# Rebalancing the low-part split of the mixture-of-experts weight tiles between the Vector and GpSimd engines, with its semaphore counts

A Trainium2 kernel in raw Bass, reviewed for correctness before it was run.

## The reference

~~~python
import math
import jax
import jax.numpy as jnp
from jax import lax
import numpy as np
D_MODEL = 1024
BATCH = 1
SEQ = 512
DEPTH = 2
HEAD_DIM = 64
ATTN_HQ = 8
ATTN_HKV = 2
ATTN_GROUP = ATTN_HQ // ATTN_HKV
WINDOW = 128
ATTN_BLOCK = 128
ROT_DIM = HEAD_DIM // 4
ROPE_THETA = 500000.0
DN_H = 4
DN_DK = 64
DN_DV = 64
DN_CONV = 4
DN_CHUNK = 64
CV_GROUPS = 4
CV_C = CV_GROUPS * HEAD_DIM
CV_K = 31
ATTN_QW = ATTN_HQ * HEAD_DIM
ATTN_KVW = ATTN_HKV * HEAD_DIM
DN_KW = DN_H * DN_DK
DN_VW = DN_H * DN_DV
D_MIX = ATTN_QW + DN_VW + CV_C
IN_SIZES = (ATTN_QW, ATTN_KVW, ATTN_KVW, DN_KW, DN_KW, DN_VW, DN_H, DN_H, DN_VW, 2 * CV_C)
N_IN = ATTN_QW + 2 * ATTN_KVW + 2 * DN_KW + 2 * DN_VW + 2 * DN_H + 2 * CV_C
D_FF = 2816
N_EXPERTS = 8
TOP_K = 2
D_FF_EXPERT = 1024
N_DENSE = (DEPTH + 1) // 2
N_MOE = DEPTH // 2
EPS = 1e-6
kernel_name = 'hymba_style_swa_deltanet_conformer_moe_adaln'
def rmsnorm(x, g):
    xf = x.astype(jnp.float32)
    y = xf * lax.rsqrt(jnp.mean(xf * xf, axis=-1, keepdims=True) + EPS)
    return (y * g.astype(jnp.float32)).astype(x.dtype)
def layernorm(x, g, b):
    xf = x.astype(jnp.float32)
    mu = jnp.mean(xf, axis=-1, keepdims=True)
    xc = xf - mu
    y = xc * lax.rsqrt(jnp.mean(xc * xc, axis=-1, keepdims=True) + EPS)
    return (y * g.astype(jnp.float32) + b.astype(jnp.float32)).astype(x.dtype)
def l2norm(x):
    return x * lax.rsqrt(jnp.sum(x * x, axis=-1, keepdims=True) + EPS)
def causal_dwconv(x, w):
    K, C = w.shape
    return lax.conv_general_dilated(x, w[:, None, :].astype(x.dtype), window_strides=(1,), padding=[(K - 1, 0)],
                                    dimension_numbers=('NWC', 'WIO', 'NWC'), feature_group_count=C)
def partial_rope(x, cos, sin):
    half = ROT_DIM // 2
    x1 = x[..., :half].astype(jnp.float32)
    x2 = x[..., half:ROT_DIM].astype(jnp.float32)
    r1 = (x1 * cos - x2 * sin).astype(x.dtype)
    r2 = (x2 * cos + x1 * sin).astype(x.dtype)
    return jnp.concatenate([r1, r2, x[..., ROT_DIM:]], axis=-1)
def swa_attention(q, k, v, sinks):
    B, S = q.shape[0], q.shape[1]
    NB = S // ATTN_BLOCK
    qb = q.reshape(B, NB, ATTN_BLOCK, ATTN_HKV, ATTN_GROUP, HEAD_DIM)
    def band(t):
        tp = jnp.pad(t, ((0, 0), (ATTN_BLOCK, 0), (0, 0), (0, 0)))
        tb = tp.reshape(B, NB + 1, ATTN_BLOCK, ATTN_HKV, HEAD_DIM)
        return jnp.concatenate([tb[:, :-1], tb[:, 1:]], axis=2)
    kb, vb = band(k), band(v)
    s = jnp.einsum('bnqhgd,bnkhd->bnhgqk', qb, kb, preferred_element_type=jnp.float32) * (HEAD_DIM ** -0.5)
    qi = jnp.arange(ATTN_BLOCK)[:, None]
    kj = jnp.arange(2 * ATTN_BLOCK)[None, :]
    diff = qi + ATTN_BLOCK - kj
    band_ok = (diff >= 0) & (diff < WINDOW)
    key_pos = jnp.arange(NB)[:, None] * ATTN_BLOCK - ATTN_BLOCK + kj
    valid = band_ok[None] & (key_pos >= 0)[:, None, :]
    s = jnp.where(valid[None, :, None, None], s, -jnp.inf)
    sink = sinks.astype(jnp.float32).reshape(1, 1, ATTN_HKV, ATTN_GROUP, 1, 1)
    m = jnp.maximum(jnp.max(s, axis=-1, keepdims=True), sink)
    p = jnp.exp(s - m)
    p = p / (jnp.sum(p, axis=-1, keepdims=True) + jnp.exp(sink - m))
    o = jnp.einsum('bnhgqk,bnkhd->bnqhgd', p.astype(v.dtype), vb)
    return o.reshape(B, S, ATTN_QW)
def gated_delta_rule(q, k, v, g, beta):
    B, S, H, DK = q.shape
    DV = v.shape[-1]
    C = DN_CHUNK
    N = S // C
    q = q * (DK ** -0.5)
    def chunk(t):
        return t.reshape(B, N, C, H, t.shape[-1]).transpose(0, 3, 1, 2, 4)
    qc, kc, vc = chunk(q), chunk(k), chunk(v)
    gc = jnp.cumsum(g.reshape(B, N, C, H).transpose(0, 3, 1, 2), axis=-1)
    bc = beta.reshape(B, N, C, H).transpose(0, 3, 1, 2)
    tril_incl = jnp.tril(jnp.ones((C, C), dtype=bool))
    strict = jnp.tril(jnp.ones((C, C), dtype=bool), -1)
    decay = jnp.exp(jnp.where(tril_incl, gc[..., :, None] - gc[..., None, :], -jnp.inf))
    kbeta = kc * bc[..., None]
    L = jnp.where(strict, jnp.einsum('bhnid,bhnjd->bhnij', kbeta, kc) * decay, 0.0)
    eye = jnp.eye(C, dtype=jnp.float32)
    T = lax.linalg.triangular_solve(eye + L, jnp.broadcast_to(eye, L.shape), left_side=True, lower=True,
                                    unit_diagonal=True)
    u = jnp.einsum('bhnij,bhnjd->bhnid', T, vc * bc[..., None])
    w = jnp.einsum('bhnij,bhnjd->bhnid', T, kbeta * jnp.exp(gc)[..., None])
    a_intra = jnp.einsum('bhnid,bhnjd->bhnij', qc, kc) * decay
    qg = qc * jnp.exp(gc)[..., None]
    kg = kc * jnp.exp(gc[..., -1:] - gc)[..., None]
    glast = jnp.exp(gc[..., -1])
    def step(state, inp):
        q_i, k_i, u_i, w_i, a_i, gl = inp
        v_new = u_i - jnp.einsum('bhck,bhkv->bhcv', w_i, state)
        o = jnp.einsum('bhck,bhkv->bhcv', q_i, state) + jnp.einsum('bhij,bhjv->bhiv', a_i, v_new)
        state = state * gl[..., None, None] + jnp.einsum('bhck,bhcv->bhkv', k_i, v_new)
        return state, o
    xs = tuple(jnp.moveaxis(t, 2, 0) for t in (qg, kg, u, w, a_intra, glast))
    s0 = jnp.zeros((B, H, DK, DV), jnp.float32)
    _, o = lax.scan(step, s0, xs)
    o = jnp.moveaxis(o, 0, 2).transpose(0, 2, 3, 1, 4)
    return o.reshape(B, S, H, DV)
def token_mixer(h, cos, sin, w_in, sinks, dn_conv_w, dn_a_log, dn_dt_bias, dn_norm_g,
                cv_dw_w, cv_dw_b, cv_ln_g, cv_ln_b, w_out):
    B, S, _ = h.shape
    f32 = jnp.float32
    proj = h @ w_in
    idx = np.cumsum(IN_SIZES)[:-1].tolist()
    aq, ak, av, dq, dk, dv, db, da, dz, cv = jnp.split(proj, idx, axis=-1)
    q = partial_rope(aq.reshape(B, S, ATTN_HQ, HEAD_DIM), cos, sin)
    k = partial_rope(ak.reshape(B, S, ATTN_HKV, HEAD_DIM), cos, sin)
    v = av.reshape(B, S, ATTN_HKV, HEAD_DIM)
    y_attn = swa_attention(q, k, v, sinks)
    qkv = jax.nn.silu(causal_dwconv(jnp.concatenate([dq, dk, dv], axis=-1), dn_conv_w))
    dq, dk, dv = jnp.split(qkv, [DN_KW, 2 * DN_KW], axis=-1)
    qd = l2norm(dq.reshape(B, S, DN_H, DN_DK).astype(f32))
    kd = l2norm(dk.reshape(B, S, DN_H, DN_DK).astype(f32))
    vd = dv.reshape(B, S, DN_H, DN_DV).astype(f32)
    beta = jax.nn.sigmoid(db.astype(f32))
    g = -jnp.exp(dn_a_log.astype(f32)) * jax.nn.softplus(da.astype(f32) + dn_dt_bias.astype(f32))
    o = gated_delta_rule(qd, kd, vd, g, beta)
    o = o * lax.rsqrt(jnp.mean(o * o, axis=-1, keepdims=True) + EPS) * dn_norm_g.astype(f32)
    o = o * jax.nn.silu(dz.reshape(B, S, DN_H, DN_DV).astype(f32))
    y_dn = o.reshape(B, S, DN_VW).astype(h.dtype)
    ca, cb = jnp.split(cv, 2, axis=-1)
    u = ca * jax.nn.sigmoid(cb)
    u = causal_dwconv(u, cv_dw_w) + cv_dw_b
    y_cv = jax.nn.silu(layernorm(u, cv_ln_g, cv_ln_b))
    return jnp.concatenate([y_attn, y_dn, y_cv], axis=-1) @ w_out
def swiglu(h, w_gate, w_up, w_down):
    return (jax.nn.silu(h @ w_gate) * (h @ w_up)) @ w_down
def moe_ffn(h, router_w, router_b, w_gate, w_up, w_down):
    B, S, D = h.shape
    t = h.reshape(B * S, D)
    logits = (t @ router_w).astype(jnp.float32) + router_b.astype(jnp.float32)
    top_v, top_i = lax.top_k(logits, TOP_K)
    top_p = jax.nn.softmax(top_v, axis=-1)
    combine = jnp.sum(jax.nn.one_hot(top_i, N_EXPERTS, dtype=jnp.float32) * top_p[..., None], axis=1)
    out = jnp.zeros_like(t)
    for e in range(N_EXPERTS):
        out = out + combine[:, e:e + 1].astype(t.dtype) * swiglu(t, w_gate[e], w_up[e], w_down[e])
    return out.reshape(B, S, D)
def modulate(x, g, shift, scale):
    return rmsnorm(x, g) * (1.0 + scale[:, None, :]) + shift[:, None, :]
def setup_inputs(seed: int = 0) -> dict:
    key = jax.random.key(seed)
    ks = jax.random.split(key, 32)
    f32 = jnp.float32
    def nrm(k, shape, s):
        return jax.random.normal(k, shape, f32) * s
    def gain(k, shape):
        return 1.0 + 0.02 * jax.random.normal(k, shape, f32)
    dt = jnp.exp(jax.random.uniform(ks[10], (DEPTH, DN_H), f32, math.log(1e-3), math.log(1e-1)))
    return {
        'x': nrm(ks[0], (BATCH, SEQ, D_MODEL), 1.0),
        'c': nrm(ks[1], (BATCH, D_MODEL), 1.0),
        'positions': jnp.broadcast_to(jnp.arange(SEQ, dtype=jnp.int32), (BATCH, SEQ)),
        'ada_w': nrm(ks[2], (DEPTH, 2, D_MODEL, 3 * D_MODEL), D_MODEL ** -0.5),
        'ada_b': nrm(ks[3], (DEPTH, 2, 3 * D_MODEL), 0.01),
        'norm_mix_g': gain(ks[4], (DEPTH, D_MODEL)),
        'norm_ffn_g': gain(ks[5], (DEPTH, D_MODEL)),
        'w_in': nrm(ks[6], (DEPTH, D_MODEL, N_IN), D_MODEL ** -0.5),
        'attn_sinks': nrm(ks[7], (DEPTH, ATTN_HQ), 0.5),
        'dn_conv_w': nrm(ks[8], (DEPTH, DN_CONV, 2 * DN_KW + DN_VW), DN_CONV ** -0.5),
        'dn_a_log': jnp.log(jax.random.uniform(ks[9], (DEPTH, DN_H), f32, 1.0, 16.0)),
        'dn_dt_bias': jnp.log(jnp.expm1(dt)),
        'dn_norm_g': gain(ks[11], (DEPTH, DN_DV)),
        'cv_dw_w': nrm(ks[12], (DEPTH, CV_K, CV_C), CV_K ** -0.5),
        'cv_dw_b': nrm(ks[13], (DEPTH, CV_C), 0.01),
        'cv_ln_g': gain(ks[14], (DEPTH, CV_C)),
        'cv_ln_b': nrm(ks[15], (DEPTH, CV_C), 0.01),
        'w_out': nrm(ks[16], (DEPTH, D_MIX, D_MODEL), D_MIX ** -0.5),
        'ffn_w_gate': nrm(ks[17], (N_DENSE, D_MODEL, D_FF), D_MODEL ** -0.5),
        'ffn_w_up': nrm(ks[18], (N_DENSE, D_MODEL, D_FF), D_MODEL ** -0.5),
        'ffn_w_down': nrm(ks[19], (N_DENSE, D_FF, D_MODEL), D_FF ** -0.5),
        'router_w': nrm(ks[20], (N_MOE, D_MODEL, N_EXPERTS), D_MODEL ** -0.5),
        'router_b': nrm(ks[21], (N_MOE, N_EXPERTS), 0.01),
        'moe_w_gate': nrm(ks[22], (N_MOE, N_EXPERTS, D_MODEL, D_FF_EXPERT), D_MODEL ** -0.5),
        'moe_w_up': nrm(ks[23], (N_MOE, N_EXPERTS, D_MODEL, D_FF_EXPERT), D_MODEL ** -0.5),
        'moe_w_down': nrm(ks[24], (N_MOE, N_EXPERTS, D_FF_EXPERT, D_MODEL), D_FF_EXPERT ** -0.5),
        'final_norm_g': gain(ks[25], (D_MODEL,)),
    }
def reference(x, c, positions, ada_w, ada_b, norm_mix_g, norm_ffn_g, w_in, attn_sinks, dn_conv_w, dn_a_log,
              dn_dt_bias, dn_norm_g, cv_dw_w, cv_dw_b, cv_ln_g, cv_ln_b, w_out, ffn_w_gate, ffn_w_up, ffn_w_down,
              router_w, router_b, moe_w_gate, moe_w_up, moe_w_down, final_norm_g):
    inv_freq = ROPE_THETA ** (-jnp.arange(0, ROT_DIM, 2, dtype=jnp.float32) / ROT_DIM)
    ang = positions.astype(jnp.float32)[..., None] * inv_freq
    cos = jnp.cos(ang)[:, :, None, :]
    sin = jnp.sin(ang)[:, :, None, :]
    c_act = jax.nn.silu(c)
    for l in range(DEPTH):
        mod = jnp.einsum('bd,kde->kbe', c_act, ada_w[l]) + ada_b[l][:, None, :]
        sh1, sc1, gt1 = jnp.split(mod[0], 3, axis=-1)
        sh2, sc2, gt2 = jnp.split(mod[1], 3, axis=-1)
        h = modulate(x, norm_mix_g[l], sh1, sc1)
        y = token_mixer(h, cos, sin, w_in[l], attn_sinks[l], dn_conv_w[l], dn_a_log[l], dn_dt_bias[l],
                        dn_norm_g[l], cv_dw_w[l], cv_dw_b[l], cv_ln_g[l], cv_ln_b[l], w_out[l])
        x = x + gt1[:, None, :] * y
        h = modulate(x, norm_ffn_g[l], sh2, sc2)
        if l % 2 == 0:
            j = l // 2
            f = swiglu(h, ffn_w_gate[j], ffn_w_up[j], ffn_w_down[j])
        else:
            j = l // 2
            f = moe_ffn(h, router_w[j], router_b[j], moe_w_gate[j], moe_w_up[j], moe_w_down[j])
        x = x + gt2[:, None, :] * f
    return rmsnorm(x, final_norm_g)
_drawn_inputs = setup_inputs
def setup_inputs(seed=0):
    import zlib
    import numpy as np
    out = dict(_drawn_inputs(seed))
    spreads = {}
    factors = {'attn_sinks': 24.516,
     'dn_norm_g': 14.619,
     'cv_dw_b': 5.292,
     'cv_ln_g': 8.277,
     'cv_ln_b': 36.106,
     'router_b': 32.625,
     'final_norm_g': 22.041,
     'norm_ffn_g': 3.161}
    for name, (base, spread) in spreads.items():
        noise = np.random.default_rng([zlib.crc32(name.encode()), seed]).standard_normal(out[name].shape)
        drawn = base * np.exp(spread * noise) if base else spread * noise
        out[name] = jnp.asarray(drawn.astype(out[name].dtype))
    for name, factor in factors.items():
        out[name] = (out[name] * factor).astype(out[name].dtype)
    return out
~~~

## The kernel before

This version passed the check below.

Parts that the change does not touch are left out, as marked.

~~~python
import numpy as np
import concourse.bass as bass
from concourse import mybir
from contextlib import ExitStack
F32 = mybir.dt.float32
F32R = mybir.dt.float32r
I32 = mybir.dt.int32
ALU = mybir.AluOpType
ACT = mybir.ActivationFunctionType
AX = mybir.AxisListType
P = 128
D = 1024
S = 512
DC = D // P
DEPTH = 2
HD = 64
HQ, HKV = 8, 2
ROT = HD // 4
DN_CONV, DN_CHUNK = 4, 64
NCH = S // DN_CHUNK
NU = 2 * NCH
CV_K = 31
D_FF = 2816
FC = D_FF // P
NE = 8
FE = 1024 // P
N_IN_TILES = 18
EPS = 1e-6
NEG = -1.0e30
Q0, K0, V0, DQ, DK, DV, DZ, CA, CB = 0, 4, 5, 6, 8, 10, 12, 14, 16
C_COLS = {}
# ... lines 32 to 38 left out
N_CONST = _at
P_COLS = {}
# ... lines 41 to 47 left out
N_PAR = _at
T_IN = [0, 70 + 16]
T_OUT = [18, 70 + 16 + 18]
T_GU0 = 26
T_DN0 = 70
T_MOE = 70 + 16 + 26
NB = 2 * S // P + NE - 1
NT = 24
NUN = NT // 2
UNITS = [("g", 0, 0), ("g", 0, 4), ("u", 0, 0), ("u", 0, 4), ("g", 1, 0), ("g", 1, 4), ("u", 1, 0), ("u", 1, 4),
         ("d", 0, 0), ("d", 1, 0), ("d", 0, 4), ("d", 1, 4)]
KD = FC // 2
U_IN = [1, 1 + 9 + 4 + 22 + 4]
U_OUT = [1 + 9, U_IN[1] + 9]
U_GU0 = U_OUT[0] + 4
U_DN0 = U_GU0 + 22
U_MOE = U_OUT[1] + 4
X_USES = [1, U_GU0, U_IN[1], U_MOE]
def constants():
# ... lines 67 to 94 left out
    put("reset", np.tile((np.arange(S) % 64 != 0) * 1.0, (P, 1)))
# ... lines 96 to 109 left out
    put("rank", np.tile(8.0 - np.arange(8), (P, 1)))
    put("before", (p[:, None] < p[None, :]) * 1.0)
    put("iota", np.tile(p * 1.0, (P, 1)))
    put("part", p[:, None] * 1.0)
    put("blocks", np.tile(np.repeat(np.arange(16.0), 8), (P, 1)))
    return c
def trunk(nc, xT, consts, params, pos, ada, w8, w11, wm, outT):
    ctx = ExitStack()
    with ctx:
        def sb(name, shape, dt=F32, stack=ctx):
            return stack.enter_context(nc.sbuf_tensor(name, [P] + shape, dt))
        sems = {}
        def sem(name):
            if name not in sems:
                sems[name] = ctx.enter_context(nc.semaphore(name))
            return sems[name]
        cst = sb("cst", [N_CONST])
        par = sb("par", [N_PAR])
# ... lines 128 to 137 left out
        sinb = sb("sinb", [S])
        rstd = sb("rstd", [S])
        with ExitStack() as room:
            scr = sb("scr", [17 * 1024], stack=room)
            proj = sb("proj", [N_IN_TILES, S], stack=room)
        with ExitStack() as room:
            adar = sb("adar", [4, DC * 256], stack=room)
            posi = sb("posi", [S], I32, stack=room)
            ang = sb("ang", [4, S], stack=room)
            cact = sb("cact", [DC], stack=room)
            adac = sb("adac", [4, 256], stack=room)
        with ExitStack() as room:
            ghi = sb("ghi", [FC, S], F32R, stack=room)
            glo = sb("glo", [FC, S], F32R, stack=room)
            sg = sb("sg", [S], stack=room)
            gt = sb("gt", [S], stack=room)
        with ExitStack() as room:
            rawm = sb("rawm", [3, 4 * S], stack=room)
            whm = sb("whm", [4, 2 * S], F32R, stack=room)
            wlm = sb("wlm", [4, 2 * S], F32R, stack=room)
            xgh = sb("xgh", [DC, P], F32R, stack=room)
            xgl = sb("xgl", [DC, P], F32R, stack=room)
            hih = sb("hih", [FE, P], F32R, stack=room)
            hil = sb("hil", [FE, P], F32R, stack=room)
            yh = sb("yh", [D], F32R, stack=room)
            yl = sb("yl", [D], F32R, stack=room)
            sgm = sb("sgm", [2, S], stack=room)
            tm = sb("tm", [2, S], stack=room)
            bc = sb("bc", [4, S], stack=room)
            G = sb("G", [4, P], F32R, stack=room)
            SC = sb("SC", [S], F32R, stack=room)
            junk = sb("junk", [S], stack=room)
            logit = sb("logit", [8 * 32], stack=room)
            rt = sb("rt", [96], stack=room)
            ebi = sb("ebi", [16], I32, stack=room)
        def rawm_tile(t):
            return rawm[:, t // 2 % 3, (t % 2) * 1024:(t % 2) * 1024 + 1024]
        def lo_counts(t):
            return (t + 1) - (t + 1) // 3, (t + 1) // 3
        h = scr[:, 0:DC * S].rearrange("p (c s) -> p c s", c=DC)
        ps = ctx.enter_context(nc.psum_tensor("ps", [P, 8, 512], F32))
        def C(name, rows=P):
            lo, hi = C_COLS[name]
            return cst[0:rows, lo:hi]
        def PR(name, n=0, w=1, rows=P):
            lo, _ = P_COLS[name]
            return par[0:rows, lo + n:lo + n + w]
        def unit(n, w=1):
            return scr[:, n * 1024:(n + w) * 1024]
        def cmp(ap):
            return ap.rearrange("p (u j) -> p u j", u=NU)
        def bdv(ap):
            return ap.rearrange("p (u a j) -> p u a j", u=NU, a=2)
        def lhs(ap, u):
            return ap[:, u * P:(u + 1) * P]
        def two(b):
            return ps[:, b:b + 2, :].rearrange("p b (u j) -> p (b u) j", j=64)
        def over2(ap):
            return ap.unsqueeze(2).broadcast_to([P, NU, 2, 64])
        def mask4(m):
            return m.rearrange("p (a j) -> p a j", a=2).unsqueeze(1).broadcast_to([P, NU, 2, 64])
        def col(ap16):
            return ap16.unsqueeze(2).broadcast_to([P, NU, 64])
        QA, KA, VA, GCJ, BJ, ET, LT, AT, VB = (unit(n) for n in (0, 1, 2, 3, 4, 5, 6, 7, 8))
        KBD, VBD, KBG, KG = unit(9, 2), unit(11, 2), unit(13, 2), unit(15, 2)
        TT, TC = unit(3), unit(4)
        MT, TTBD, XBD = unit(9, 2), unit(11, 2), unit(1, 2)
        UC, WBD = unit(5), unit(13, 2)
        ST, STBD = unit(3)[:, 0:128], unit(3)[:, 256:512]
        VN, VNBD = unit(4)[:, 0:128], unit(4)[:, 256:512]
        gcI, bI, egl, t16, sI, kgI = (small[:, n * 16:n * 16 + 16] for n in range(6))
        mx, negm, esk, den, rden, rsum = ([small[:, 96 + 48 * a + 8 * n:104 + 48 * a + 8 * n] for a in range(2)]
                                          for n in range(6))
        SM = [unit(3 + 2 * a, 2).rearrange("p (h k) -> p h k", h=8) for a in range(2)]
        EX = [unit(7 + 2 * a, 2).rearrange("p (h k) -> p h k", h=8) for a in range(2)]
        PT = unit(11).rearrange("p (c k q) -> p c k q", c=4, k=2)
        VTOK = unit(12)[:, 0:512].rearrange("p (n d) -> p n d", n=4)
        CTMP = unit(12)[:, 512:1024]
        ROTT = unit(13, 3)[:, 0:5 * S].rearrange("p (c s) -> p c s", c=5)
        BA = unit(16)[0:8, 0:512]
        BROW = unit(14)[0:8, 512:1024]
        GROW = unit(15)[0:8, 0:512]
        GTMP = unit(15)[0:8, 512:1024]
        DCONV_STEPS = 6 * (2 * DN_CONV - 1)
        block = ctx.enter_context(nc.Block())
        @block.sync
        def _(sp):
            sp.dma_start(cst[:], consts).then_inc(sem("inputs_in"), 16)
            sp.dma_start(par[:], params).then_inc(sem("inputs_in"), 16)
            sp.dma_start(x[:], xT.rearrange("(c p) s -> p c s", p=P)).then_inc(sem("inputs_in"), 16)
            sp.dma_start(posi[:], pos.partition_broadcast(P)).then_inc(sem("inputs_in"), 16)
            def load_ada(i, j, first=False):
                if not first:
                    sp.wait_ge(sem("ada_acc"), 4 * i + j - 3)
                sp.dma_start(adar[:, j, :], ada[bass.ds(4 * i + j, 1), :, :].rearrange("a p n -> p (a n)"))\
                    .then_inc(sem(f"ada_in{j}"), 16)
            for j in range(4):
                load_ada(0, j, True)
            for j in range(2):
                sp.dma_start(raw[:, j, 0:DC * P], w8[j, :, :]).then_inc(sem(f"tile_in{j}"), 16)
            with sp.Fori(1, 12) as i:
                for j in range(4):
                    load_ada(i, j)
            def load_tile(src, n, slot, g, width):
                sp.wait_ge(sem("lo_ready"), g - 1)
                sp.dma_start(raw[:, slot, 0:width], src[bass.ds(n, 1), :, :].rearrange("a p n -> p (a n)"))\
                    .then_inc(sem(f"tile_in{slot}"), 16)
            with sp.Fori(1, T_DN0 // 2) as i:
                for j in range(2):
                    load_tile(w8, 2 * i + j, j, 2 * i + j, DC * P)
            with sp.Fori(0, 8) as i:
                for j in range(2):
                    load_tile(w11, 2 * i + j, j, 2 * i + j + T_DN0, KD * P)
            with sp.Fori(0, (T_MOE + 2 - T_DN0 - 16) // 2) as i:
                for j in range(2):
                    load_tile(w8, 2 * i + j + T_DN0, j, 2 * i + j + T_DN0 + 16, DC * P)
            sp.wait_ge(sem("htok_lo"), 4)
            def load_unit(b, expert, u, first=False):
                at = expert * NUN + u
                if not isinstance(at, int):
                    at = sp.snap(at, min_val=0, max_val=NE * NUN - 1)
                if not first:
                    back, t = (0, 2 * (u - 3) + 1) if u >= 3 else (1, 2 * (u + NUN - 3) + 1)
                    nd, npool = lo_counts(t)
                    split = 16 * (b - back) + nd
                    sp.wait_ge(sem("lom_dve"), split)
                    sp.wait_ge(sem("lom_pool"), split)
                sp.dma_start(rawm[:, u % 3, :], wm[bass.ds(at, 1), :, :].rearrange("a p n -> p (a n)"))\
                    .then_inc(sem(f"unit_in{u % 3}"), 16)
            sp.wait_ge(sem("eb_ready"), 1)
            first = sp.value_load(ebi[0:1, 0:1], min_val=0, max_val=NE - 1)
            for u in range(NUN):
                load_unit(0, first, u, u < 3)
            with sp.Fori(1, NB) as b:
                expert = sp.value_load(ebi[0:1, bass.ds(b, 1)], min_val=0, max_val=NE - 1)
                for u in range(NUN):
                    load_unit(b, expert, u)
            for u in range(2):
                load_unit(NB, 0, u)
            sp.wait_ge(sem("out_ready"), DC)
            sp.dma_start(outT.rearrange("(c p) s -> p c s", p=P), h).then_inc(sem("stored"), 16)
            sp.wait_ge(sem("stored"), 16)
        @block.gpsimd
        def _(pool):
            for name in ("bank_free0", "bank_free1", "glo_ready"):
                pool.sem_inc(sem(name), 1)
            pool.sem_inc(sem("tilem_done"), 4)
            pool.sem_inc(sem("xm_done"), DC)
            steps = 0
            for layer in range(DEPTH):
                for j in range(2):
                    pool.wait_ge(sem(f"bank_free{j}"), U_IN[layer] + 9)
                pool.wait_ge(sem("ba_copied"), layer + 1)
                pool.wait_ge(sem("h_ready"), 16 * layer + 8)
                for n in range(6):
                    o = unit(0, 3)[:, n * S:(n + 1) * S]
                    src = proj[:, DQ + n, :]
                    for d in range(DN_CONV):
                        w = PR("dconv", (layer * 6 + n) * 4 + DN_CONV - 1 - d)
                        if d == 0:
                            pool.tensor_scalar(o, src, w, None, ALU.mult).then_inc(sem("dconv_step"), 1)
                        else:
                            pool.tensor_scalar(CTMP[:, d:], src[:, :S - d], w, None, ALU.mult).then_inc(sem("dconv_step"), 1)
                            pool.wait_ge(sem("dconv_step"), steps + 1)
                            pool.tensor_tensor(o[:, d:], o[:, d:], CTMP[:, d:], ALU.add).then_inc(sem("dconv_step"), 1)
                            steps += 1
                        steps += 1
                        pool.wait_ge(sem("dconv_step"), steps)
            def low(b, t):
                pool.wait_ge(sem("him_ready"), NT * b + t + 1)
                pool.tensor_tensor(wlm[:, t % 4, :], rawm_tile(t), whm[:, t % 4, :].bitcast(F32), ALU.subtract)\
                    .then_inc(sem("lom_pool"), 2)
            with pool.Fori(0, NB) as b:
                for t in range(2, NT, 3):
                    low(b, t)
            low(NB, 2)
        @block.tensor
        def _(pe):
            pe.wait_ge(sem("inputs_in"), 64)
            with pe.Fori(0, 12) as i:
                for j in range(4):
                    pe.wait_ge(sem("ada_acc"), 4 * i + j + 1)
                    for m in range(2):
                        ins = pe.matmul(ps[:, 7, bass.ds(8 * i + 2 * j + m, 1)], adac[:, j, m * P:m * P + P],
                                        C("ones")[:, 0:1], start=True, stop=True)
                    ins.then_inc(sem("ada_used"), 1)
            def squares(s):
                pe.wait_ge(sem("sq_ready"), s + 1)
                for k in range(DC):
                    ins = pe.matmul(ps[:, 2, :], C("ones"), h[:, k, :], start=(k == 0), stop=(k == DC - 1))
                ins.then_inc(sem("ssum_ready"), 1)
            def tile(g, slot, b, rhs_hi, rhs_lo, k0, kn, start, stop):
                pe.wait_ge(sem("lo_ready"), g + 1)
                n = 0
                for k in range(kn):
                    w_hi = whi[:, slot, k * P:(k + 1) * P]
                    w_lo = wlo[:, slot, k * P:(k + 1) * P]
                    for a, r in ((w_hi, rhs_hi), (w_hi, rhs_lo), (w_lo, rhs_hi)):
                        ins = pe.matmul(ps[:, b, :], a, r[:, k0 + k, :], start=(start and n == 0),
                                        stop=(stop and n == 3 * kn - 1))
                        n += 1
                ins.then_inc(sem("tile_done"), 1)
            def pairs(iters, g0, u0, rhs_hi, rhs_lo, base=0, ubase=0, hidden=None):
                with pe.Fori(0, iters) as i:
                    for j in range(2):
                        if hidden is not None and j == 0:
                            pe.wait_ge(sem("glo_ready"), hidden)
                        pe.wait_ge(sem(f"bank_free{j}"), u0 + ubase + i)
                        tile(g0 + base + 2 * i + j, j, j, rhs_hi, rhs_lo, 0, DC, True, True)
            def h_ready(s):
                pe.wait_ge(sem("h_ready"), 8 * s + 8)
            for layer in range(DEPTH):
# ... lines 350 to 493 left out
                else:
# ... lines 495 to 529 left out
                            ins.then_inc(sem("gather_done"), 1)
                    def scatter(chunks, b):
                        for n in chunks:
                            if n >= 4:
                                pe.wait_ge(sem("xm_done"), DC * b + DC + n - 3)
                            pe.matmul(ps[:, 4 + n % 4, :], yh[:, n * P:(n + 1) * P], SC[:], start=True, stop=False)
                            pe.matmul(ps[:, 4 + n % 4, :], yl[:, n * P:(n + 1) * P], SC[:], start=False, stop=True)\
                                .then_inc(sem("scatter_done"), 1)
                    def turn(b, half):
                        pe.wait_ge(sem("tm_ready"), 2 * b + half + 1)
                        for q in range(4):
                            ins = pe.transpose(ps[:, 4 + half, q * P:(q + 1) * P], tm[:, half, q * P:(q + 1) * P], C("ident"))
                        ins.then_inc(sem("turn_done"), 1)
                    pe.wait_ge(sem("htok_lo"), 4)
                    gather(0)
                    with pe.Fori(0, NB) as b:
                        for t in range(NT):
                            what, half, k0 = UNITS[t // 2]
                            k0 += 2 * (t % 2)
                            if t == 0:
                                pe.wait_ge(sem("xgh_ready"), b + 1)
                                pe.wait_ge(sem("xgl_ready"), b + 1)
                            if t == 4:
                                pe.wait_ge(sem("y_ready"), b + 1)
                                pe.wait_ge(sem("SC_ready"), b + 1)
                                scatter(range(0, 4), b)
                            if t == 8:
                                scatter(range(4, 8), b)
                            if t == 12:
                                pe.wait_ge(sem("xm_done"), DC * b + 2 * DC)
                                turn(b, 0)
                            if t == 16:
                                pe.wait_ge(sem("hil_ready"), 2 * b + 1)
                            if t == 20:
                                turn(b, 1)
                                gather(b + 1)
                                pe.wait_ge(sem("hil_ready"), 2 * b + 2)
                            nd, npool = lo_counts(t)
                            if t % 3 == 2:
                                pe.wait_ge(sem("lom_pool"), 16 * b + 2 * npool)
                            else:
                                pe.wait_ge(sem("lom_dve"), 16 * b + nd)
                            bank = {"g": 2 * half, "u": 2 * half + 1, "d": 6 + half}[what]
                            ah, al = (hih, hil) if what == "d" else (xgh, xgl)
                            for q in range(2):
                                k = k0 + q
                                w_hi = whm[:, t % 4, q * S:(q + 1) * S]
                                w_lo = wlm[:, t % 4, q * S:(q + 1) * S]
                                pe.matmul(ps[:, bank, :], ah[:, k, :], w_hi, start=(k == 0), stop=False)
                                pe.matmul(ps[:, bank, :], ah[:, k, :], w_lo, start=False, stop=False)
                                ins = pe.matmul(ps[:, bank, :], al[:, k, :], w_hi, start=False, stop=(k == DC - 1))
                            ins.then_inc(sem("tilem_done"), 1)
                    pe.wait_ge(sem("y_ready"), NB + 1)
                    pe.wait_ge(sem("SC_ready"), NB + 1)
                    scatter(range(DC), NB)
            squares(4)
        @block.scalar
        def _(act):
            count = {}
            def mark(ins, name, n=1):
                count[name] = count.get(name, 0) + n
                ins.then_inc(sem(name), 1)
                act.wait_ge(sem(name), count[name])
            def split(slot, g, use, width=DC * P):
                act.wait_ge(sem(f"tile_in{slot}"), use)
                if not (isinstance(g, int) and g < 2):
                    act.wait_ge(sem("tile_done"), g - 1)
                act.activation(whi[:, slot, 0:width], raw[:, slot, 0:width], ACT.Copy).then_inc(sem("hi_ready"), 1)
            def use_of(g_half):
                return 16 * g_half + 16
            def norm(s):
                if s == 4:
                    act.wait_ge(sem("xm_done"), DC * (NB + 2))
                    act.wait_ge(sem("lom_pool"), 16 * NB + 2)
                    act.wait_ge(sem("lom_dve"), 16 * NB + 3)
                elif s:
                    for j in range(2):
                        act.wait_ge(sem(f"bank_free{j}"), X_USES[s])
                act.activation(h, x[:], ACT.Square).then_inc(sem("sq_ready"), 1)
                act.wait_ge(sem("ssum_ready"), s + 1)
                act.activation(rstd[:], ps[:, 2, :], ACT.Sqrt, scale=1.0 / D, bias=C("eps")).then_inc(sem("rms_ready"), 1)
                if s == 4:
                    return
                for k in range(DC):
                    act.wait_ge(sem("hn_ready"), 8 * s + k + 1)
                    mark(act.activation(h[:, k, :], h[:, k, :], ACT.Identity, scale=sclg[:, s, k:k + 1],
                                        bias=mod[:, s * 24 + k:s * 24 + k + 1]), "hs_ready")
                    if s < 3:
                        act.activation(hhi[:, k, :], h[:, k, :], ACT.Copy).then_inc(sem("hhi_ready"), 1)
            act.wait_ge(sem("inputs_in"), 64)
            act.activation(cact[:, 0:DC], PR("c", 0, DC), ACT.Silu).then_inc(sem("cact_ready"), 1)
            act.wait_ge(sem("ang_ready"), 2)
            act.activation(sinb[:], ang[:, 2, :], ACT.Sin).then_inc(sem("sincos"), 1)
            act.activation(cosb[:], ang[:, 3, :], ACT.Sin).then_inc(sem("sincos"), 1)
            for g in range(2):
                split(g, g, 16)
            act.wait_ge(sem("mod_ready"), 2)
            for layer in range(DEPTH):
                v = layer + 1
                norm(2 * layer)
                g0 = T_IN[layer]
                with act.Fori(0, 9) as i:
                    for j in range(2):
                        split(j, g0 + 2 * i + j + 2, 16 * i + 8 * g0 + 32)
                        act.wait_ge(sem("tile_done"), g0 + 2 * i + j + 1)
                        act.activation(proj[:, bass.ds(2 * i + j, 1), :], ps[:, j:j + 1, :], ACT.Copy)\
                            .then_inc(sem(f"bank_free{j}"), 1)
                for j in range(2):
                    act.wait_ge(sem(f"bank_free{j}"), U_IN[layer] + 9)
                def exps(n):
                    a, lo = n % 2, P if n == 0 else 0
                    act.wait_ge(sem("mx_ready"), 4 * layer + n + 1)
                    act.wait_ge(sem("sm_ready"), 4 * layer + n + 1)
# ... lines 643 to 707 left out
                with act.Fori(0, 4) as i:
                    for j in range(2):
                        split(j, g0 + 2 * i + j + 2, 16 * i + 8 * g0 + 32)
                norm(2 * layer + 1)
                def gate_up(g0, k0, u0, off=0, uoff=0):
                    def step(i, j, width):
                        split(j, g0 + off + 2 * i + j + 2, 16 * i + 8 * (g0 + off) + 32, width)
                    def one(i, width):
                        step(i, 0, width)
# ... lines 717 to 721 left out
                        act.activation(ghi[:, bass.ds(i, 1), :], gt[:].unsqueeze(1), ACT.Copy).then_inc(sem("ghi_ready"), 1)
                    return one
                if layer == 0:
                    one = gate_up(T_GU0, 0, U_GU0)
# ... lines 726 to 729 left out
                    with act.Fori(0, 7) as i:
                        for j in range(2):
                            split(j, T_DN0 + 2 * i + j + 2, 16 * i + 8 * T_DN0 + 32, KD * P)
                    for j in range(2):
                        split(j, T_DN0 + 16 + j, 16 * 7 + 8 * T_DN0 + 32)
                else:
                    for c in range(4):
# ... lines 737 to 744 left out
                    def high(b, t):
                        if t % 2 == 0:
                            act.wait_ge(sem(f"unit_in{t // 2 % 3}"), 64 * b + 16 * (t // 6) + 16)
                        act.wait_ge(sem("tilem_done"), NT * b + t + 1)
                        act.activation(whm[:, t % 4, :], rawm_tile(t), ACT.Copy).then_inc(sem("him_ready"), 1)
                    def tokens(b):
# ... lines 751 to 760 left out
                    tokens(0)
                    with act.Fori(0, NB) as b:
                        for t in range(NT):
                            if t + 4 < NT:
                                high(b, t + 4)
                            else:
                                high(b + 1, t + 4 - NT)
                            if t in (3, 11):
                                act.activation(sgm[:, t // 8, :], ps[:, 2 * (t // 8), :], ACT.Silu)\
# ... lines 770 to 781 left out
        def _(dve):
# ... lines 783 to 792 left out
            def tt(out, a, b, op=ALU.mult):
                return dve.tensor_tensor(out, a, b, op)
            def stt(out, a, s, b, op0=ALU.mult, op1=ALU.add):
                return dve.scalar_tensor_tensor(out=out, in0=a, scalar=s, in1=b, op0=op0, op1=op1)
            def split(slot, g, width=DC * P):
                dve.wait_ge(sem("hi_ready"), g + 1)
                dve.tensor_tensor(wlo[:, slot, 0:width], raw[:, slot, 0:width], whi[:, slot, 0:width].bitcast(F32),
                                  ALU.subtract).then_inc(sem("lo_ready"), 1)
            def norm(s):
                dve.wait_ge(sem("rms_ready"), s + 1)
                link(dve.reciprocal(rstd[:], rstd[:]))
                if s == 4:
                    for k in range(DC):
                        stt(h[:, k, :], x[:, k, :], PR("fg", k), rstd[:], ALU.mult, ALU.mult).then_inc(sem("out_ready"), 1)
                    return
                for k in range(DC):
                    tt(h[:, k, :], x[:, k, :], rstd[:]).then_inc(sem("hn_ready"), 1)
                if s == 3:
                    return
                for k in range(DC):
                    dve.wait_ge(sem("hhi_ready"), 8 * s + k + 1)
# ... lines 814 to 838 left out
            for g in range(2):
                split(g, g)
            dve.wait_ge(sem("cact_ready"), 1)
            def ada_groups(i, pair, first):
# ... lines 843 to 864 left out
            for layer in range(DEPTH):
# ... lines 866 to 868 left out
                with dve.Fori(0, 9) as i:
                    for j in range(2):
                        split(j, g0 + 2 * i + j + 2)
                dve.wait_ge(sem("ba_done"), v)
                dve.tensor_copy(BA, ps[0:8, 3, :]).then_inc(sem("ba_copied"), 1)
# ... lines 874 to 1028 left out
                with dve.Fori(0, 4) as i:
                    for j in range(2):
                        split(j, g0 + 2 * i + j + 2)
                        residual(2 * i + j, j, g0 + 2 * i + j + 1, layer * 48 + 16, U_OUT[layer] + i)
                for j in range(2):
                    dve.wait_ge(sem(f"bank_free{j}"), X_USES[2 * layer + 1])
                norm(2 * layer + 1)
                def gate_up(i, g0, k0, u0, width):
                    for j in range(2):
                        split(j, g0 + 2 * i + j + 2, width)
                    dve.wait_ge(sem("tile_done"), g0 + 2 * i + 2)
                    dve.wait_ge(sem("bank_free0"), u0 + i + 1)
# ... lines 1041 to 1045 left out
                if layer == 0:
# ... lines 1047 to 1050 left out
                    def down(i, widths):
                        for j in range(2):
                            for half in range(2):
                                split(half, T_DN0 + 4 * i + 2 * j + half + 2, widths[j])
                            residual(2 * i + j, j, T_DN0 + 4 * i + 2 * j + 2, 24 + 16, U_DN0 + i)
                    with dve.Fori(0, 3) as i:
# ... lines 1057 to 1061 left out
                else:
                    def slot(n):
                        return logit[:, n * 32:(n + 1) * 32].rearrange("p (t e) -> p t e", t=4)
                    def four(n):
                        return small[:, 204 + 4 * n:208 + 4 * n]
                    def wide(ap):
                        return ap.unsqueeze(2).broadcast_to([P, 4, NE])
                    dve.wait_ge(sem("logits_done"), 1)
                    link(tt(slot(0), ps[:, 3, 0:32].rearrange("p (t e) -> p t e", t=4),
# ... lines 1071 to 1111 left out
                    def along(ap4):
                        return ap4.unsqueeze(2).broadcast_to([P, 4, P])
                    for q, src in enumerate((4, 5, 3, 2)):
                        if q:
                            dve.wait_ge(sem("bc_done"), q)
                        mark(tt(diag, ident3, along(four(src))), "diag_ready")
                    dve.wait_ge(sem("bc_done"), 4)
                    dve.wait_ge(sem("bc_ready"), 4)
                    jcol, pslot = rt[:, 56:57], rt[:, 80:81]
                    link(dve.tensor_copy(jcol, C("part")))
                    dve.memset(yh[:].bitcast(I32), 0).then_inc(sem("zeroed"), 1)
                    dve.memset(SC[:].bitcast(I32), 0).then_inc(sem("SC_ready"), 1)
                    dve.memset(yl[:].bitcast(I32), 0).then_inc(sem("y_ready"), 1)
                    iota3 = C("iota").unsqueeze(1).broadcast_to([P, 4, P])
                    j4 = junk[:].rearrange("p (c j) -> p c j", c=4)
                    ADDS = {4: (0, 1), 5: (2,), 6: (3,), 8: (4, 5), 9: (6,), 10: (7,)}
                    PER = 9
                    local = [0]
                    def step(ins, b):
                        local[0] += 1
                        ins.then_inc(sem("block_step"), 1)
                        dve.wait_ge(sem("block_step"), PER * b + local[0])
                    def token_to_slot(link, parts=range(3)):
                        if 0 in parts:
                            link(tt(G[:], along(four(4)), iota3, ALU.is_equal))
                        if 1 in parts:
                            link(tt(j4, along(four(5)), iota3, ALU.is_equal))
                            tt(G[:], G[:].bitcast(F32), j4, ALU.add).then_inc(sem("G_ready"), 1)
                        if 2 in parts:
                            link(dve.tensor_scalar(small[:, 220:228], small[:, 220:228], -float(P), None, ALU.add))
                    def slot_to_token(link):
                        link(dve.tensor_scalar(junk[:], bc[:, 0, :], jcol, None, ALU.is_equal))
                        stt(SC[:], bc[:, 1, :], jcol, junk[:], ALU.is_equal, ALU.add).then_inc(sem("SC_ready"), 1)
                    def slot_weight(link):
                        link(stt(junk[:], bc[:, 0, :], jcol, bc[:, 2, :], ALU.is_equal, ALU.mult))
                        link(dve.tensor_reduce(rt[:, 81:82], junk[:], AX.X, ALU.add))
                        link(stt(junk[:], bc[:, 1, :], jcol, bc[:, 3, :], ALU.is_equal, ALU.mult))
                        link(dve.tensor_reduce(rt[:, 82:83], junk[:], AX.X, ALU.add))
                        tt(pslot, rt[:, 81:82], rt[:, 82:83], ALU.add).then_inc(sem("pslot_ready"), 1)
                        link(dve.tensor_scalar(jcol, jcol, float(P), None, ALU.add))
                    def low(b, t):
                        if t % 3 != 2:
                            dve.wait_ge(sem("him_ready"), NT * b + t + 1)
                            tt(wlm[:, t % 4, :], rawm_tile(t), whm[:, t % 4, :].bitcast(F32), ALU.subtract)\
                                .then_inc(sem("lom_dve"), 1)
                    def tokens(b):
                        dve.wait_ge(sem("gather_done"), 2 * b + 2)
                        dve.tensor_copy(xgl[:], ps[:, 2:4, :].rearrange("p b (k s) -> p (b k) s", s=P))\
                            .then_inc(sem("xgl_ready"), 1)
                    def add(n, b):
                        dve.wait_ge(sem("scatter_done"), DC * b + n + 1)
                        dve.wait_ge(sem("xm_done"), DC * b + n + 1)
                        stt(x[:, n, :], ps[:, 4 + n % 4, :], mod[:, 88 + n:89 + n], x[:, n, :]).then_inc(sem("xm_done"), 1)
                    def times(b, half):
                        dve.wait_ge(sem("tilem_done"), NT * b + 8 * half + 12)
                        dve.wait_ge(sem("sgm_ready"), 2 * b + half + 1)
                        tt(tm[:, half, :], sgm[:, half, :], ps[:, 2 * half + 1, :]).then_inc(sem("tm_ready"), 1)
                    def hidden(b, half):
                        dve.wait_ge(sem("hih_ready"), 2 * b + half + 1)
                        tt(hil[:, 4 * half:4 * half + 4, :], ps[:, 4 + half, :].rearrange("p (k s) -> p k s", s=P),
                           hih[:, 4 * half:4 * half + 4, :].bitcast(F32), ALU.subtract).then_inc(sem("hil_ready"), 1)
                    token_to_slot(link)
                    for t in range(4):
                        low(0, t)
                    tokens(0)
                    with dve.Fori(0, NB) as b:
                        for t in range(NT):
                            if t + 4 < NT:
                                low(b, t + 4)
                            else:
                                low(b + 1, t + 4 - NT)
                            if t in (0, 1):
                                token_to_slot(lambda ins: step(ins, b), ((0,), (1, 2))[t])
                            if t == 7:
                                times(b, 0)
                            for n in ADDS.get(t, ()):
                                add(n, b)
                            if t == 10:
                                slot_to_token(lambda ins: step(ins, b))
                            if t == 11:
# ... lines 1192 to 1203 left out
                    for n in range(DC):
                        add(n, NB)
                    dve.wait_ge(sem("xm_done"), DC * (NB + 2))
            norm(4)
def _chunks(a):
    return a.reshape((-1, P) + a.shape[1:]).swapaxes(0, 1)
def _tiles(w):
    k, n = w.shape
    return w.reshape(k // P, P, n // P, P).transpose(2, 1, 0, 3).reshape(n // P, P, k)
def kernel(**inputs):
    import concourse.bacc as _bacc
# ... lines 1215 to 1249 left out
    put("dng", np.tile(a["dn_norm_g"].T, (2, 1)))
# ... lines 1251 to 1261 left out
    args = [nc.dram_tensor(f"in_{k}", v.shape, mybir.dt.from_np(v.dtype), kind="ExternalInput").ap()
            for k, v in arrays.items()]
    out = nc.dram_tensor("out_T", (D, S), F32, kind="ExternalOutput").ap()
    trunk(nc, *args, out)
    r = _run(nc, [{f"in_{k}": v for k, v in arrays.items()}], core_ids=[0])
    return np.ascontiguousarray(r.results[0]["out_T"].T)[None]
~~~

## The change

Each expert weight tile is split into a rounded high part and a low remainder `rawm - whm`, and the subtraction is shared by two engines. GpSimd is the slower engine for a two-input elementwise operation, so its share drops from every third tile to every fourth, six of 24 per block, and the Vector engine takes the other eighteen. GpSimd's increment rises from 2 to 3 so that both `lom_pool` and `lom_dve` still advance by the same total, now 18, per block. The loader can therefore keep one threshold for both semaphores.

~~~diff
--- before.py
+++ after.py
@@ -172,9 +172,9 @@
             ebi = sb("ebi", [16], I32, stack=room)
         def rawm_tile(t):
             return rawm[:, t // 2 % 3, (t % 2) * 1024:(t % 2) * 1024 + 1024]
         def lo_counts(t):
-            return (t + 1) - (t + 1) // 3, (t + 1) // 3
+            return (t + 1) - (t + 2) // 4, (t + 2) // 4
         h = scr[:, 0:DC * S].rearrange("p (c s) -> p c s", c=DC)
         ps = ctx.enter_context(nc.psum_tensor("ps", [P, 8, 512], F32))
         def C(name, rows=P):
             lo, hi = C_COLS[name]
@@ -258,9 +258,9 @@
                     at = sp.snap(at, min_val=0, max_val=NE * NUN - 1)
                 if not first:
                     back, t = (0, 2 * (u - 3) + 1) if u >= 3 else (1, 2 * (u + NUN - 3) + 1)
                     nd, npool = lo_counts(t)
-                    split = 16 * (b - back) + nd
+                    split = 18 * (b - back) + nd
                     sp.wait_ge(sem("lom_dve"), split)
                     sp.wait_ge(sem("lom_pool"), split)
                 sp.dma_start(rawm[:, u % 3, :], wm[bass.ds(at, 1), :, :].rearrange("a p n -> p (a n)"))\
                     .then_inc(sem(f"unit_in{u % 3}"), 16)
@@ -305,11 +305,11 @@
                         pool.wait_ge(sem("dconv_step"), steps)
             def low(b, t):
                 pool.wait_ge(sem("him_ready"), NT * b + t + 1)
                 pool.tensor_tensor(wlm[:, t % 4, :], rawm_tile(t), whm[:, t % 4, :].bitcast(F32), ALU.subtract)\
-                    .then_inc(sem("lom_pool"), 2)
+                    .then_inc(sem("lom_pool"), 3)
             with pool.Fori(0, NB) as b:
-                for t in range(2, NT, 3):
+                for t in range(2, NT, 4):
                     low(b, t)
             low(NB, 2)
         @block.tensor
         def _(pe):
@@ -564,12 +564,12 @@
                                 turn(b, 1)
                                 gather(b + 1)
                                 pe.wait_ge(sem("hil_ready"), 2 * b + 2)
                             nd, npool = lo_counts(t)
-                            if t % 3 == 2:
-                                pe.wait_ge(sem("lom_pool"), 16 * b + 2 * npool)
+                            if t % 4 == 2:
+                                pe.wait_ge(sem("lom_pool"), 18 * b + 3 * npool)
                             else:
-                                pe.wait_ge(sem("lom_dve"), 16 * b + nd)
+                                pe.wait_ge(sem("lom_dve"), 18 * b + nd)
                             bank = {"g": 2 * half, "u": 2 * half + 1, "d": 6 + half}[what]
                             ah, al = (hih, hil) if what == "d" else (xgh, xgl)
                             for q in range(2):
                                 k = k0 + q
@@ -599,10 +599,10 @@
                 return 16 * g_half + 16
             def norm(s):
                 if s == 4:
                     act.wait_ge(sem("xm_done"), DC * (NB + 2))
-                    act.wait_ge(sem("lom_pool"), 16 * NB + 2)
-                    act.wait_ge(sem("lom_dve"), 16 * NB + 3)
+                    act.wait_ge(sem("lom_pool"), 18 * NB + 3)
+                    act.wait_ge(sem("lom_dve"), 18 * NB + 3)
                 elif s:
                     for j in range(2):
                         act.wait_ge(sem(f"bank_free{j}"), X_USES[s])
                 act.activation(h, x[:], ACT.Square).then_inc(sem("sq_ready"), 1)
@@ -1149,9 +1149,9 @@
                         link(dve.tensor_reduce(rt[:, 82:83], junk[:], AX.X, ALU.add))
                         tt(pslot, rt[:, 81:82], rt[:, 82:83], ALU.add).then_inc(sem("pslot_ready"), 1)
                         link(dve.tensor_scalar(jcol, jcol, float(P), None, ALU.add))
                     def low(b, t):
-                        if t % 3 != 2:
+                        if t % 4 != 2:
                             dve.wait_ge(sem("him_ready"), NT * b + t + 1)
                             tt(wlm[:, t % 4, :], rawm_tile(t), whm[:, t % 4, :].bitcast(F32), ALU.subtract)\
                                 .then_inc(sem("lom_dve"), 1)
                     def tokens(b):
~~~

## The check

The check is the build for the chip, then a run in the instruction-level simulator with its race detector on. The run must end, and the outputs must be finite and agree with the reference within bounds. The ways it can end:

A. it passes
B. a data race: two accesses to the same memory (SBUF, PSUM or DRAM) that nothing orders, a PSUM bank conflict among them
C. a semaphore race: a wait that different increments can meet, or an increment or clear that is not ordered with a wait and can change what the wait sees
D. deadlock or hang: instructions wait on each other for ever, whether the build finds the cycle, the simulator stops, or the run times out
E. NaN or inf turns up in an output or on the way
F. wrong values: finite, but they differ from the reference by more than the check allows
G. a read of memory that was never written or still holds another tile's data, or an access out of bounds
H. the build refuses the kernel: no space, an operand or instruction that the hardware rules do not allow, or a check of the builder such as low-precision accumulation
I. the chip stops the program with an error

## The review, before the run

**Tile ownership.** GpSimd runs `range(2, NT, 4)`, which is tiles 2, 6, 10, 14, 18 and 22. The Vector engine runs `t % 4 != 2`, the other eighteen. Every tile has exactly one owner. The trailing tiles 0 to 3 of block NB split as 0, 1, 3 on the Vector engine and `low(NB, 2)` on GpSimd.

**Counts.** `(t + 2) // 4` gives 0, 1, 1, 2, 6 at t = 1, 2, 5, 6, 23, which is the number of GpSimd tiles up to and including t. Per block, `lom_pool` gains 6 × 3 = 18 and `lom_dve` gains 18 × 1. PE's waits `18 * b + 3 * npool` and `18 * b + nd` therefore name exactly the increment of tile t. Each semaphore has one producing engine. The largest value is 18·15 + 3 = 273, below `tilem_done`, which already reaches 364.

**Reuse of rawm (loader).** The loader compares both semaphores with `18 * (b - back) + nd`, where t is odd.
- For t = 4m+3, nd = 3m+3, so GpSimd must have finished m+1 tiles, the last being t−1. This is exact.
- For t = 4m+1, nd = 3m+2, which rounds up to m+1 GpSimd tiles, the last being t+1. This is stricter than needed. Tile t+1 lies in unit u−2, already loaded, and its high part needs only PE tile t−3, so no cycle forms.
- Across the block edge, u = 0, 1, 2 give t = 19, 21, 23 and nd = 15, 17, 18. These need 5, 6 and 6 GpSimd tiles, the last being 18, 22 and 22, all in units loaded before.

The old rule could wait for tile t+2, so the new one looks less far ahead. ScalarE's read of the slot is covered because each low part follows `him_ready`.

**Reuse of wlm.** GpSimd now always writes slot 2. Its wait on `him_ready` follows ScalarE's `tilem_done >= NT*b + t + 1`. With the initial 4 increments, that means PE has finished tile t−4 in the same slot. NT = 24 is a multiple of 4, so the slots line up across blocks.

**Final norm.** `h` overlays the first 16 KiB of the room, which is `rawm` slots 0 and 1. The waits `18 * NB + 3` on both semaphores cover the trailing reads: one GpSimd tile × 3 and three Vector tiles × 1.

**Vector program order.** This is the doubtful area. The Vector engine newly takes tiles 5, 8, 11, 17, 20 and 23. At step t it now blocks on PE tile t for t = 1, 4, 7, 13, 16, 19.
- Step 4: PE tile 4 needs `y_ready`, `SC_ready` and scatter 0 to 3, all fed from the previous block or the opening memsets.
- Step 7: PE tile 7 needs nothing later than that, and `times(b, 0)` needs it anyway.
- Step 13: PE tile 12 needs all adds (done by step 10) and `tm_ready` (step 7).
- Step 16: PE tile 16 needs `hil_ready >= 2*b + 1`, so `hidden(b, 0)` must stand at step 15 or earlier. The old split left tile 20 to GpSimd, so step 16 used to be a legal place. The call is in left-out lines. `turn(b, 0)` precedes PE tile 12, so a place before step 16 can be legal.
- Step 19: PE tile 19 comes before the wait for `2*b + 2`, so it is safe.

Steps 20 to 23 handle tiles 0 to 3 of the next block, whose ownership did not change.

**Lost implicit waits.** The Vector engine no longer waits for tiles 6, 10, 18 and 22. The visible helpers `add`, `times`, `hidden` and `tokens` carry their own waits.

**Numerics and legality.** The same fp32 subtraction into the same float32r tile already runs on both engines. Operands are in SBUF only, with no new allocation. An increment of 3 is the same form as the increment of 2 that passed, and `18 * b` is the same kind of expression as `NT * b`.

Least trust: the placement of `hidden(b, 0)` against the Vector engine's new tile 20. After it comes any stale constant 16 for these semaphores in the left-out lines.

A 85%, B 3%, C 2%, D 7%, E 0.5%, F 1%, G 0.5%, H 0.7%, I 0.3%.

Forecast: A.

## The result

The version passed the check.

## Which parts matter

Each of these was run through the same check:

- the change without its part at lines 309 to 311 (from `.then_inc(sem("lom_pool"), 2)`) of the kernel before: failed with a data race ("RaceCondition: Single-core race (core 0) / WRITE(wlm) without proper synchronization with prior op WRITE(wlm) which is DVE instruction #1117, but this WRITE is only synchronized with DVE instructions through #1114. / Prior Instruction I-5444 : DVE TensorTensor wait:S[him_ready]>=R[DVE_tmp_5441] out=[dt.float32r@wlm_set+1024:[[4096, 128], [1, 1024]]] in=[dt.float32@rawm_set+5120:[[6144, 128], [1, 1024]], dt.float32@whm_set+1024:[[4096, 128], [1, 1024]]] op=AluOpType.subtract  update:S[lom_dve]++1")
- the change without its part at lines 568 to 571 (from `if t % 3 == 2:`) of the kernel before: failed with a data race ("RaceCondition: Single-core race (core 0) / READ(whm) without proper synchronization with prior op WRITE(whm) which is Activation instruction #415, but this READ is only synchronized with Activation instructions through #414. / Prior Instruction I-3614 : ACT Activation wait:S[tilem_done]>=R[Activation_tmp_3611] out=[dt.float32r@whm_set+1024:[[4096, 128], [1, 1024]]] in=[dt.float32@rawm_set+5120:[[6144, 128], [1, 1024]], 0, 1, 0] func=ActivationFunctionType.Copy  update:S[him_ready]++1")
- the change without its part at lines 603 to 604 (from `act.wait_ge(sem("lom_pool"), 16 * NB + 2)`) of the kernel before: failed with a data race ("RaceCondition: Single-core race (core 0) / WRITE(scr) without proper synchronization with prior op READ(rawm) which is Pool instruction #180, but this WRITE is only synchronized with Pool instructions through #179. / Prior Instruction I-685 :  PL TensorTensor out=[dt.float32r@wlm_set+2048:[[4096, 128], [1, 1024]]] in=[dt.float32@rawm_set+2048:[[6144, 128], [1, 1024]], dt.float32@whm_set+2048:[[4096, 128], [1, 1024]]] op=AluOpType.subtract  update:S[lom_pool]+=3")

## Why

The change moves one tile per four, instead of one per three, to GpSimd. It holds because ownership, increments and thresholds move together.

**One writer per tile.** GpSimd runs `for t in range(2, NT, 4)` and the Vector engine runs `if t % 4 != 2:`, so each of the 24 tiles has one owner. The run without the GpSimd part kept `range(2, NT, 3)` and an increment of 2. It failed with `WRITE(wlm) without proper synchronization with prior op WRITE(wlm)`. The prior Vector instruction uses `wlm_set+1024` (slot 1, so t % 4 = 1) and `rawm_set+5120` (unit slot 2, odd half). Only tiles 5 and 17 fit both. The old GpSimd range contains both tiles, so two engines then own them. The later write is not printed, but this double ownership fits.

**PE waits on the owner.** `if t % 4 == 2:` selects `lom_pool` at `18 * b + 3 * npool`; otherwise PE waits on `lom_dve` at `18 * b + nd`. Each value is exactly the increment of tile t. Without this part PE failed with `READ(whm) without proper synchronization with prior op WRITE(whm)`. Those operands again fit only tiles 5 and 17.
- At t = 5 the old test picks `lom_pool` with `16 * b + 2 * npool`, where npool is now 1. In trip 0 that is 2, met by GpSimd's tile 2, which adds 3.
- At t = 17 in trip 0 the value is 8, met at 9, after tile 10.

At t = 5 no printed wait orders PE after the Vector engine's low part, nor therefore after ScalarE's high part of that tile, which is the hazard named. At t = 17 the earlier wait on `hil_ready` may do so, since the place of its producer `hidden(b, 0)` is left out. The low-part wait also carries the ordering for `whm`.

**Final reuse of the room.** `h` overlays `rawm` slots 0 and 1. With NB = 15, GpSimd runs 15·6 + 1 = 91 tiles and ends at 273, which `18 * NB + 3` demands. The old 242 is met after 81 tiles. That run failed with `WRITE(scr)` against GpSimd's read at `rawm_set+2048`, writing `wlm_set+2048`, which only tiles 2 and 14 fit. The message says synchronized `through #179`, prior op `#180`, so it was short by one. The `xm_done` wait already orders the tiles PE consumed, which leaves the trailing `low(NB, 2)`. The count comes near: 84 convolution steps and 91 low parts make 175 of the 180, and what the other five are is not shown.

**Loader.** `split = 18 * (b - back) + nd` serves both semaphores because 6 × 3 = 18 × 1. For t = 4m+3 it names GpSimd tile t−1. For t = 4m+1 it rounds up to tile t+1, which lies in unit u−2, already requested, so no cycle arises. Keeping 16 here would fall 2 counts further behind per block and could let the load overwrite a unit still being read (not run).

**Other slips, not run.** With the old `lo_counts`, PE at tile 14 would demand 15 in trip 0, which is GpSimd's fifth tile, 18. Its high part waits for PE's tile 14, which PE issues only after that wait, so the two would stall if no data race at an earlier tile ended the run first. With the old Vector guard, tile 5 and five others would have no owner.

**What the evidence does not settle.** The third run restored both old waits in `norm`, and the report names only the GpSimd read, so the need for the `lom_dve` wait is not shown. Lines 1192 to 1203 are left out. The pass shows that the Vector order there does not deadlock, not where each call stands. No run shown measures whether the new split is faster.

## On a chip

The simulator pass leaves the gain in time open, and no chip run is shown. The Trainium skill's page "SBUF — State Buffer" says that a Vector instruction with two SBUF inputs contends with a GpSimd instruction that reads SBUF, the later one blocking. Both engines' subtractions are of that form in the code, so the balance of six to eighteen has to be timed there.

## The review in hindsight

The forecast was right. The deciding step was the count: "PE's waits `18 * b + 3 * npool` and `18 * b + nd` therefore name exactly the increment of tile t", joined to the table of owners. The left-out runs bear on the same places: one owner per tile, PE waiting on that owner, and the trailing reads before `h` is written. The review named all three and gave the right line for each. Its remark that `18 * NB + 3` covers "the trailing reads" matches the third run, which fell exactly one GpSimd instruction short.

One step was right although part of its support is left out. For step 4 the review wrote that `y_ready` and `SC_ready` are "all fed from the previous block or the opening memsets". The `SC_ready` producer is printed at step 10, but for later blocks no printed line increments `y_ready`. The Vector engine newly takes tile 8, so at step 4 it blocks on PE tile 4, which waits on `y_ready`. The threshold bears the review out: trip b asks for `b + 1`, the opening memset gives one, and every trip runs the same loop body, so increments of earlier trips meet it. A Vector-side producer late in the body, like that of `SC_ready` at step 10, therefore closes no cycle there. `hidden(b, 0)` at step 16 is different, because `2 * b + 1` asks for an increment of the same trip, and it was rightly flagged. The pass shows that neither place closes a cycle.

## What to carry to other kernels

When work is moved between two engines by a modulus, list every place that repeats the cadence: both producers, the consumer's choice of semaphore, the buffer loader, and any later phase that reuses the memory. Three of these left at the old cadence each gave a data race in the runs above. Check with numbers that each wait names the increment of the tile it needs, because a stale threshold can be met early by a larger increment. A wait for one operand may also carry the ordering of another, as PE's low-part wait did for `whm`.
